# A change to a kernel

A Trainium2 kernel in raw Bass. Each change is traced through the code before it is run; then its result is given, and at the end why.

## The inputs

From the reference program:

~~~python
D_MODEL = 1024
BATCH = 1
SEQ = 512
DEPTH = 2
GRID_W = 64
CTX_LEN = 256
HEAD_DIM = 64
N_HEADS = D_MODEL // HEAD_DIM
A_HEADS = 3 * N_HEADS // 8
A_KV = 2
B_HEADS = N_HEADS // 4
C_HEADS = N_HEADS - A_HEADS - B_HEADS
C_KV = 2
MIX_WIDTH = N_HEADS * HEAD_DIM
WINDOW = 128
A_BLOCK = 128
NA_KH = 8
NA_KW = 16
NA_QCOLS = 16
NA_SLAB = NA_QCOLS + NA_KW
C_BLOCK = 128
FFN_HIDDEN = ((8 * D_MODEL + 3 * 256 - 1) // (3 * 256)) * 256
ROPE_THETA = 10000.0
EPS = 1e-6
NEG_INF = -1e30
_IN_WIDTHS = (A_HEADS * HEAD_DIM, A_KV * HEAD_DIM, A_KV * HEAD_DIM,
              B_HEADS * HEAD_DIM, B_HEADS * HEAD_DIM, B_HEADS * HEAD_DIM,
              C_HEADS * HEAD_DIM, C_KV * HEAD_DIM, C_KV * HEAD_DIM)
IN_WIDTH = sum(_IN_WIDTHS)
IN_SPLIT_POINTS = tuple(int(v) for v in np.cumsum(_IN_WIDTHS)[:-1])
kernel_name = 'hymba_style_diffusion_hybrid_block'
_drawn_inputs = setup_inputs
def setup_inputs(seed: int = 0) -> dict:
    key = jax.random.key(seed)
    ks = jax.random.split(key, 17)
    f32 = jnp.float32
    def nrm(k, shape, s):
        return jax.random.normal(k, shape, f32) * s
    return {
        'x': nrm(ks[0], (BATCH, SEQ, D_MODEL), 1.0),
        'c': nrm(ks[1], (BATCH, D_MODEL), 1.0),
        'ctx': nrm(ks[2], (BATCH, CTX_LEN, D_MODEL), 1.0),
        'c_ctx': nrm(ks[3], (D_MODEL,), 1.0),
        'w_mod': nrm(ks[4], (DEPTH, D_MODEL, 6 * D_MODEL), 0.5 * D_MODEL ** -0.5),
        'b_mod': nrm(ks[5], (DEPTH, 6 * D_MODEL), 0.01),
        'norm_attn': 1.0 + nrm(ks[6], (DEPTH, D_MODEL), 0.01),
        'norm_ffn': 1.0 + nrm(ks[7], (DEPTH, D_MODEL), 0.01),
        'w_in': nrm(ks[8], (DEPTH, D_MODEL, IN_WIDTH), D_MODEL ** -0.5),
        'qk_norm': 1.0 + nrm(ks[9], (DEPTH, 6, HEAD_DIM), 0.01),
        'sink': nrm(ks[10], (DEPTH, A_HEADS), 0.5),
        'rpb': nrm(ks[11], (DEPTH, B_HEADS, 2 * NA_KH - 1, 2 * NA_KW - 1), 0.1),
        'w_out': nrm(ks[12], (DEPTH, MIX_WIDTH, D_MODEL), MIX_WIDTH ** -0.5),
        'w_gate': nrm(ks[13], (DEPTH, D_MODEL, FFN_HIDDEN), D_MODEL ** -0.5),
        'w_up': nrm(ks[14], (DEPTH, D_MODEL, FFN_HIDDEN), D_MODEL ** -0.5),
        'w_down': nrm(ks[15], (DEPTH, FFN_HIDDEN, D_MODEL), FFN_HIDDEN ** -0.5),
    }
def setup_inputs(seed=0):
    import zlib
    import numpy as np
    out = dict(_drawn_inputs(seed))
    spreads = {}
    factors = {'b_mod': 4.519, 'norm_attn': 8.0, 'norm_ffn': 8.0, 'qk_norm': 8.0, 'sink': 8.0, 'rpb': 8.0}
    for name, (base, spread) in spreads.items():
        noise = np.random.default_rng([zlib.crc32(name.encode()), seed]).standard_normal(out[name].shape)
        drawn = base * np.exp(spread * noise) if base else spread * noise
        out[name] = __import__('jax').numpy.asarray(drawn.astype(out[name].dtype))
    for name, factor in factors.items():
        out[name] = (out[name] * factor).astype(out[name].dtype)
    return out
~~~

## The kernel

This version passes the check below. Parts that the changes do not touch are left out, as marked.

~~~python
from contextlib import ExitStack
import numpy as np
import concourse.bass as bass
from concourse import mybir
F32 = mybir.dt.float32
I32 = mybir.dt.int32
F32R = mybir.dt.float32r
F16 = mybir.dt.float16
BF16 = mybir.dt.bfloat16
ALU = mybir.AluOpType
ACT = mybir.ActivationFunctionType
AX_X = mybir.AxisListType.X
P = 128
D = 1024
KT = D // P
LAT, CTX = 512, 256
TOK = LAT + CTX
DEPTH = 2
GRID_W, ROWS = 64, 8
HD = 64
FT = 22
CHUNKS = [8, 8, 6]
# ... lines 23 to 28 left out
N_MOD = 6 * KT
# ... lines 30 to 34 left out
ATTN_MOD = [(0, m) for m in range(MOD_FIRST, FFN_GATE)]
LATE = ([(0, m, 2, 2) for m in range(FFN_GATE, N_MOD, 2)] + [(1, m, 2, 2) for m in range(0, MOD_FIRST, 2)]
# ... lines 37 to 117 left out
    before = [p for p in STEPS[:g] if p["layer"] == s["layer"]][-2:]
# ... lines 119 to 121 left out
    return sum(what(s) for s in STEPS[:g])
# ... lines 123 to 151 left out
def trunk(nc, x, c, ctx, c_ctx, w_mod, b_mod, norm_attn, norm_ffn, w_in, qk_norm, sink, rpb, w_out,
# ... lines 153 to 155 left out
    with ExitStack() as stack:
        at = [(nc.sbuf_base + 63) // 64 * 64]
        def place(name, shape, dt, where=None):
            size = (2 if dt in (F16, BF16) else 4) * int(np.prod(shape[1:]))
            addr = at[0] if where is None else where
            if where is None:
                at[0] += (size + 63) // 64 * 64
            return nc.alloc_sbuf_tensor_at(name, shape, dt, offset=addr)
        def sem(name):
            return stack.enter_context(nc.semaphore(name))
        x_t = place("x_t", [P, KT, TOK], F32)
        raw_w = [place(f"raw_w{i}", [P, 8, P], F32) for i in range(2)]
        split_w = [place(f"split_w{i}", [P, 2, 8, P], F32R) for i in range(2)]
# ... lines 169 to 172 left out
        ones16 = place("ones16", [P, P], BF16)
# ... lines 174 to 183 left out
        score_scale = place("score_scale", [P, 3, DEPTH * 3], F32)
        v_max = place("v_max", [P, DEPTH * 4, 2], F32)
        v_scale = place("v_scale", [P, DEPTH * 4, 2], F32)
        act_scale = place("act_scale", [P, DEPTH, 3], F32)
        act_bound = place("act_bound", [P, 4 * KT], F32)
# ... lines 189 to 194 stand in the diff
        fold = place("fold", [4, 2], F32)
        inv_tok = [place(f"inv_tok{i}", [P, 12], F32) for i in range(2)]
        root_tok = [place(f"root_tok{i}", [P, 12], F32) for i in range(2)]
        sinks = place("sinks", [P, DEPTH * 6], F32)
        mod = place("mod", [P, DEPTH, N_MOD, 2], F32)
        gain = place("gain", [P, DEPTH, 2, KT, 2], F32)
        norm_at = at[0]
# ... lines 202 to 215 left out
        b0 = at[0]
        v = place("v", [P, 64 * 128], F16)
        ks = place("ks", [P, 8, 2, TOK], F16)
        qs = place("qs", [P, 16, TOK], F16)
        window32 = place("window32", [P, 2, P], F32, b0 + 45056)
        inv_row = [place(f"inv_row{i}", [12, P], F32, b0 + 46080 + i * 512) for i in range(2)]
        for i, where in enumerate((a0, b0 + 24576, b0 + 47104, b0)):
# ... lines 223 to 229 stand in the diff
        q_raw = [place(f"q_raw{i}", [P, TOK], F32, c0 + 10240 + i * 3072) for i in range(2)]
        q_sin = place("q_sin", [P, LAT], F32, c0 + 16384)
        q_split = [place(f"q_split{i}", [P, 2, TOK], F16, c0 + 18432 + i * 3072) for i in range(2)]
        scaled = [place(f"scaled{i}", [P, TOK], F32, c0 + 16384 + i * 3072) for i in range(2)]
        scaled_ffn = [place(f"scaled_ffn{i}", [P, TOK], F32, c0 + 8192 + i * 3072) for i in range(2)]
        mod_rows = place("mod_rows", [2, MOD_FIRST * P], F32, c0 + 2048)
        mod_chunk = [place(f"mod_chunk{i}", [P, 8, 2 * P], F32, b0 + 49152 + i * 8192) for i in range(2)]
# ... lines 237 to 242 stand in the diff
        pair_w = [place(f"pair_w{i}", [P, 2, 2, 8, P], F16, where)
                  for i, where in enumerate((b0 + 30720, b0 + 39936, a0 + 24576, a0 + 32768))]
# ... lines 245 to 249 left out
        acc = [stack.enter_context(nc.psum_tensor(f"acc{i}", [P, 1024], F32)) for i in range(2)]
        side = stack.enter_context(nc.psum_tensor("side", [P, 1024], F32))
# ... lines 252 to 259 left out
        raw_in = [sem(f"raw_in{i}") for i in range(2)]
# ... lines 261 to 273 left out
        filled, zeros_set = sem("filled"), sem("zeros_set")
        pair_in = [sem(f"pair_in{i}") for i in range(4)]
# ... lines 276 to 281 stand in the diff
        masks_ready, sinks_ready = sem("masks_ready"), sem("sinks_ready")
        scale_step, rows_ready, scale_ps, scale_ready = sem("scale_step"), sem("rows_ready"), sem("scale_ps"), sem("scale_ready")
# ... lines 284 to 303 left out
        silu_done, prod_done, hid_hi, hid_lo = sem("silu_done"), sem("prod_done"), sem("hid_hi"), sem("hid_lo")
# ... lines 305 to 310 left out
        def u_out(l):
            return u_in(l) + 16 + (len(ATTN_MOD) if l == 0 else 0)
        def u_gate(l, ch):
            return u_out(l) + KT + sum(2 * n + KT for n in CHUNKS[:ch])
        def u_down(l, ch):
            return u_gate(l, ch) + 2 * CHUNKS[ch]
        def u_pair(l, f, s):
            ch = sum(f >= sum(CHUNKS[:c + 1]) for c in range(len(CHUNKS)))
            return u_gate(l, ch) + 2 * (f - sum(CHUNKS[:ch])) + s
        ring = []
        for ll in range(DEPTH):
# ... lines 322 to 329 stand in the diff
        def freed(u):
            r = ring_of[u]
            return ring[r - 2][0] + 1 if r >= 2 else None
        def width(l):
            return TOK if l < DEPTH - 1 else LAT
        def parts(w):
            return [(0, 0, LAT), (1, LAT, TOK)][:1 if w == LAT else 2]
# ... lines 337 to 347 left out
        def _(sp):
# ... lines 349 to 356 left out
            def load_in(l, j):
                u = u_in(l) + j
                for half in range(2):
                    c_ = QKV[j][3][half]
                    sp.dma_start(raw_w[u % 2][:, :, 64 * half:64 * half + 64],
                                 w_in[l, :, c_:c_ + 64].rearrange("(k p) n -> p k n", p=P)
                                 ).then_inc(raw_in[u % 2], 16)
# ... lines 364 to 372 left out
            sp.dma_start(sinks[:, :], bass.AP(sink.tensor, 0, [[0, P], [1, DEPTH * 6]])).then_inc(consts_in, 16)
# ... lines 374 to 377 left out
            sp.dma_start(bias_dram.rearrange("a (b c) -> a b c", c=64), zeros[0:n_rows, :, :].broadcast_to((n_rows, 12, 64))).then_inc(zero_in, 16)
            def load_mod(n):
                ll, m = ATTN_MOD[n]
                u = u_mod(n)
                sp.wait_ge(split_ready, u - 1)
                sp.dma_start(raw_w[u % 2][:, :, :], w_mod[ll, :, P * m:P * m + P].rearrange("(k p) n -> p k n", p=P)
                             ).then_inc(raw_in[u % 2], 16)
# ... lines 385 to 424 left out
            for l in range(DEPTH):
                def load_out(j):
                    u = u_out(l) + j
                    sp.wait_ge(split_ready, ring_of[u] - 1)
                    for half in range(2):
                        rows = raw_w[u % 2][64 * half:64 * half + 64]
                        for k0, n, r0, step in ((0, 3, 192 * half, 64), (3, 2, 384 + 64 * half, 128), (5, 3, 640 + 192 * half, 64)):
                            src = bass.AP(w_out.tensor, (l * D + r0) * D + P * j, [[D, 64], [step * D, n], [1, P]])
                            sp.dma_start(rows[:, k0:k0 + n, :], src).then_inc(raw_in[u % 2], 16)
                for j in range(16):
# ... lines 435 to 440 stand in the diff
                        sp.dma_start(bass.AP(bias_dram.tensor, 1, [[768, n_rows], [49, 16], [1, 31]]),
                                     bass.AP(rpb.tensor, 0, [[31, n_rows], [0, 16], [1, 31]])).then_inc(bias_rows_in, 16)
# ... lines 443 to 468 left out
                sp.wait_ge(unit_done, u_in(l) + 16)
# ... lines 470 to 484 left out
                def load_pair(f):
                    if f < 2:
                        sp.wait_ge(ot_ps, l * KT + 1)
                    elif f < 4:
                        sp.wait_ge(unit_done, u_out(l) + KT)
                    else:
                        sp.wait_ge(pair_ready, 2 * (l * FT + f - 1))
                    for s, w in enumerate((w_gate, w_up)):
# ... lines 493 to 503 stand in the diff
                        load_pair(j - 2)
                for ch, n in enumerate(CHUNKS):
# ... lines 506 to 515 stand in the diff
            sp.wait_ge(out_in, 64)
        @block.gpsimd
        def _(pool):
            pool.memset(ones[:, :], 1.0).then_inc(filled, 1)
            pool.memset(eps[:, :], EPS).then_inc(filled, 1)
            pool.memset(ones16[:, :], 1.0).then_inc(filled, 1)
            pool.memset(zeros[:, :, :], 0.0).then_inc(zeros_set, 1)
            def split(u, n):
                slot = u % 2
                pool.wait_ge(raw_in[slot], landed(u))
                if freed(u):
                    pool.wait_ge(unit_done, freed(u))
                pool.tensor_scalar(split_w[slot][:, 0, 0:n, :], raw_w[slot][:, 0:n, :], 1.0, 0.0,
                                   ALU.mult, ALU.add).then_inc(hi_w, 1)
                pool.wait_ge(hi_w, ring_of[u] + 1)
                pool.tensor_tensor(split_w[slot][:, 1, 0:n, :], raw_w[slot][:, 0:n, :],
                                   split_w[slot][:, 0, 0:n, :].bitcast(F32), ALU.subtract).then_inc(split_ready, 1)
            for l in range(DEPTH):
                def rope_cos(j):
# ... lines 535 to 541 left out
                    pool.tensor_tensor(q_raw[qi % 2][:, 0:LAT], q_n[i % 2][:, :], cos[:, :], ALU.mult).then_inc(q_cos_ready, 1)
# ... lines 543 to 553 left out
                def bias_tables(h, i):
                    if h == 0 and i == 0:
# ... lines 556 to 558 left out
                        pool.wait_ge(unit_done, u_in(l) + 16)
                    if i == 0:
                        pool.tensor_scalar(wide[:, h, :, :], wide[:, h, :, :], score_scale[:, 1, 3 * l + 1:3 * l + 2], 0.0,
                                           ALU.mult, ALU.add).then_inc(bias_x8, 1)
# ... lines 563 to 574 left out
                def take_output(k):
# ... lines 576 to 586 left out
                    if s["local"]:
                        pool.tensor_tensor(o[:, 0:4, s["o"]:s["o"] + HD], o_sum[gk % 2][:, :, :], r, ALU.mult).then_inc(o_ready, 1)
                    else:
                        pool.tensor_tensor(o[:, 4:6, s["o"]:s["o"] + 2 * HD].rearrange("p t (h d) -> p t h d", h=2),
                                           o_sum[gk % 2][:, :, :].rearrange("p (t h) d -> p t h d", h=2),
                                           r.rearrange("p (t h) d -> p t h d", h=2), ALU.mult).then_inc(o_ready, 1)
# ... lines 593 to 615 left out
                def split_pair(f, s):
                    n = 2 * (l * FT + f) + s
                    raw, w = pair_raw[home(f)][:, s, :, :], pair_w[home(f)]
                    pool.wait_ge(weight_hi, n + 1)
                    pool.tensor_scalar(raw, raw, weight_scale[:, 1, 2 * f + s:2 * f + s + 1], 0.0, ALU.mult, ALU.add
                                       ).then_inc(weight_mul, 1)
                    pool.wait_ge(weight_mul, n + 1)
                    pool.tensor_tensor(w[:, s, 1, :, :], raw, w[:, s, 0, :, :], ALU.subtract).then_inc(pair_ready, 1)
                for j in range(1 + l, KT):
                    split(u_out(l) + j, 8)
                split_pair(0, 0)
# ... lines 627 to 646 stand in the diff
            pe.wait_ge(ident_in, 16)
            pe.transpose(small[:, 0:P], rows_v[:, :], ident[:, :])
            pe.transpose(small[:, P:P + N_ROWS], rows_c[:, :], ident[0:N_ROWS, 0:N_ROWS]).then_inc(vec_ps, 1)
# ... lines 650 to 658 left out
            pe.transpose(side[:, 0:N_ROWS], rows_s[:, :], ident[0:N_ROWS, 0:N_ROWS]).then_inc(scale_ps, 1)
# ... lines 660 to 670 left out
            def modulation(n):
# ... lines 672 to 681 left out
                pe.wait_ge(split_ready, ring_of[u] + 1)
# ... lines 683 to 686 left out
                mm.then_inc(unit_done, 1)
# ... lines 688 to 724 left out
            def dense_tile(slot, weights, k, n, moving, w, wait_low=None):
# ... lines 726 to 732 left out
                if k == n - 1:
                    mm.then_inc(unit_done, 1)
            def dense(slot, weights, n, moving, w, each_k=None):
                for k in range(n):
                    if each_k:
                        each_k(k)
                    dense_tile(slot, weights, k, n, moving, w)
# ... lines 740 to 746 left out
            def sum_weights(l, f):
# ... lines 748 to 752 left out
                    pe.wait_ge(filled, 3)
                if f == 0:
# ... lines 755 to 760 stand in the diff
                    pe.wait_ge(vec_ready, 1)
                    first_modulations(0)
# ... lines 763 to 944 left out
                for j in range(KT):
                    u = u_out(l) + j
                    pe.wait_ge(split_ready, ring_of[u] + 1)
# ... lines 948 to 952 left out
                    if j == 0:
                        pe.wait_ge(bound_step, 3 * (l + 1))
                        pe.matmul(mod_ps[:, 2:3], ones[:, :], act_scale[:, l, 0:1], start=True, stop=True).then_inc(bound_ps, 1)
# ... lines 956 to 959 left out
                for ch, n in enumerate(CHUNKS):
                    f0 = sum(CHUNKS[:ch])
                    pe.wait_ge(resid, 32 * l + KT * (ch + 1) - 1)
                    def late_modulation(i):
                        pe.wait_ge(mod_step, sum(LATE_STEPS[:i + 1]))
# ... lines 965 to 973 left out
                    def gate_up(f):
                        n = l * FT + f
                        for s, drained in ((0, silu_done), (1, prod_done)):
# ... lines 977 to 979 left out
                            if s == 1:
                                pe.wait_ge(resid, 32 * l + KT * (ch + 1))
# ... lines 982 to 986 left out
                    for f in range(f0, f0 + n):
                        if f == 0:
                            pe.wait_ge(pair_ready, 2 * (l * FT + 1))
                            if l:
                                pe.wait_ge(silu_done, l * FT)
                                pe.wait_ge(prod_done, l * FT)
                            pe.wait_ge(resid, 32 * l + KT)
                            dense_pair([pair_w[home(0)][:, s, :, :, :] for s in range(2)], act16, width(l), act_tile, act_tile_low)
                        else:
# ... lines 996 to 1001 stand in the diff
                    def hidden_tile(k):
                        if k in (0, n - 1):
                            pe.wait_ge(hid_lo, l * FT + f0 + (n - 1 if k == 0 else n))
                    def last_down(k):
# ... lines 1006 to 1016 stand in the diff
                pe.wait_ge(resid, 32 * DEPTH)
                if t >= 2:
                    pe.wait_ge(y_act if t % 2 == 0 else y_dve, t // 2)
                for k in range(KT):
                    mm = pe.transpose(acc[t % 2][:, P * k:P * k + P], x_t[:, k, P * t:P * t + P], ident[:, :])
                mm.then_inc(y_ps, 1)
        @block.scalar
        def _(sc):
# ... lines 1025 to 1037 left out
            for k in range(0, KT, 2):
                sc.wait_ge(xt_ps, k + 1)
                sc.activation(x_t[:, k, :], acc[0][:, 0:TOK], ACT.Copy).then_inc(xt_act, 1)
            def squares(nu, w, ready, between=None):
                for k in range(KT):
                    if between:
                        between(k)
                    ready(k)
                    if k == 0:
                        if nu % 2:
                            sc.wait_ge(q_normed, N_QK * (nu // 2 + 1))
                        elif nu:
                            sc.wait_ge(scaled_ready, nu * KT)
                    elif k >= 3:
                        sc.wait_ge(ssq_part, nu * N_ADD + k - 2)
                    elif nu % 2:
                        sc.wait_ge(q_ssq, N_QK * (nu // 2 + 1))
                    elif nu:
                        sc.wait_ge(ssq_done, nu)
                    dst = sq[k % 2] if k else inv
                    sc.activation(dst[:, 0:w], x_t[:, k, 0:w], ACT.Square).then_inc(sq_ready, 1)
# ... lines 1059 to 1074 left out
            for l in range(DEPTH):
                def ready(k, l=l):
# ... lines 1077 to 1079 left out
                            sc.wait_ge(filled, 2)
                    else:
                        sc.wait_ge(resid, 32 * l - KT + k + 1)
# ... lines 1083 to 1089 stand in the diff
                    sc.activation(mod_rows[:, 512 * i:512 * i + 512], src, ACT.Copy).then_inc(mod_rows_ready, 1)
                if l == 0:
                    take_rows(0)
# ... lines 1093 to 1106 left out
                def take_row(j):
# ... lines 1108 to 1114 left out
                    sc.activation(inv_row[i % 2][0:n, :], mod_ps[0:n, 32:32 + P], ACT.Copy).then_inc(q_row, 1)
# ... lines 1116 to 1124 left out
                def round_high(j):
# ... lines 1126 to 1132 left out
                    sc.activation(q_split[i % 2][:, 0, 0:w], q_raw[i % 2][:, 0:w], ACT.Copy).then_inc(t_hi, 1)
                for j in range(16):
                    take_root(j - 1)
                    swap_halves(j - 3)
                    if j < 16:
                        kind, t, _, _ = QKV[j]
                        slot = (u_in(l) + j) % 2
                        raw = raw_q[j % 3]
                        w = TOK if kind[0] != "q" else width(l)
                        sc.wait_ge(unit_done, u_in(l) + j + 1)
# ... lines 1143 to 1167 left out
                def softmax(g):
# ... lines 1169 to 1174 left out
                    sc.activation(prob[g % 3][:, 1 - s["sink"]:1 + n], src, ACT.Exp, bias=stat[:, 1, i:i + 1],
                                  scale=score_scale[:, 0, gi:gi + 1], accum_out=stat[:, 2, i:i + 1]).then_inc(exps, 1)
                def take_modulation(n):
                    ps = turned_at[BANK_AT["m", n] % 3]
                    if n < len(ATTN_MOD):
                        sc.wait_ge(unit_done, u_mod(n) + 1)
                    if n:
                        ll, m = ATTN_MOD[n - 1]
# ... lines 1183 to 1185 left out
                    if n < len(ATTN_MOD):
                        sc.activation(mod_row[n % 2][:, :], ps[0:4, 0:P], ACT.Copy).then_inc(mod_row_ready, 1)
                def turned_high(g):
# ... lines 1189 to 1191 left out
                    for c, (a, b) in enumerate(s["chunks"], upto(g, n_chunks)):
                        sc.wait_ge(prob_ps, c + 1)
                        sc.activation(prob_t[g % 4][:, 0, a:b], turned_at[BANK_AT["p", c] % 3][:, 0:b - a], ACT.Copy).then_inc(prob_hi, 1)
# ... lines 1195 to 1221 left out
                def square_pair(f):
                    loads = sum(home(p) == home(f) for p in range(f + 1)) + l * sum(home(p) == home(f) for p in range(FT))
                    for s in range(2):
                        sc.wait_ge(pair_in[home(f)], 32 * loads)
                        if l or f or s:
                            sc.wait_ge(weight_sq, 2 * (l * FT + f) + s)
                        sc.activation(squares_out[:, :], pair_raw[home(f)][:, s, :, :].rearrange("p k n -> p (k n)"), ACT.Square,
                                      accum_out=weight_sum[:, 2 * f + s:2 * f + s + 1]).then_inc(weight_sq, 1)
                def round_pair(f):
                    sc.wait_ge(weight_scaled, l * FT + f + 1)
                    if f >= 4:
                        sc.wait_ge(unit_done, u_pair(l, f - 2, 1) + 1)
                    elif f >= 2:
                        sc.wait_ge(unit_done, u_out(l) + KT)
# ... lines 1236 to 1241 stand in the diff
                    if k in (4, 5):
                        round_pair(k - 4)
                squares(2 * l + 1, w, lambda k: sc.wait_ge(resid, 32 * l + k + 1), first_pairs)
                take_norm_root(2 * l + 1, w)
                shifted(2 * l + 1, l, w)
                def late_chunk(i, part):
                    for h, (which, half) in enumerate(LATE_HALVES):
                        if which != i or half != part:
                            continue
                        ll, m = LATE[i][0], LATE[i][1] + 2 * half
                        if h >= 2:
                            sc.wait_ge(mod_half, h - 1)
                        sc.dma_start(mod_chunk[h % 2][:, :, :],
                                     w_mod[ll, :, P * m:P * (m + 2)].rearrange("(k p) n -> p k n", p=P)
                                     ).then_inc(mod_chunk_in[h % 2], 16)
                for ch, n in enumerate(CHUNKS):
                    f0 = sum(CHUNKS[:ch])
# ... lines 1259 to 1264 stand in the diff
                        sc.activation(silu_g[:, 0:w], acc[0][:, 0:w], ACT.Silu, scale=weight_scale[:, 2, 2 * f:2 * f + 1]
                                      ).then_inc(silu_done, 1)
                        if l == 0 and f in LATE_AT:
                            late_chunk(LATE_AT.index(f), 1)
                        sc.wait_ge(prod_done, l * FT + f + 1)
# ... lines 1270 to 1275 stand in the diff
        @block.vector
        def _(ve):
            def power_of_two(x):
                return ve.tensor_scalar(x.bitcast(I32), x.bitcast(I32), 0x7F800000, None, ALU.bitwise_and)
            ve.wait_ge(vec_ps, 1)
            ve.tensor_copy(vecs[:, :], small[:, 0:P + N_ROWS]).then_inc(vec_ready, 1)
            ve.tensor_reduce(row_max[0:N_ROWS, 0:1], rows_c[:, :], AX_X, ALU.max, apply_absolute_value=True).then_inc(scale_step, 1)
# ... lines 1283 to 1285 left out
            ve.tensor_scalar(row_max[0:N_ROWS, 1:2], row_max[0:N_ROWS, 0:1], 2.0 ** -11, 2.0 ** -30, ALU.mult, ALU.max).then_inc(scale_step, 1)
            ve.wait_ge(scale_step, 3)
            ve.reciprocal(row_max[0:N_ROWS, 2:3], row_max[0:N_ROWS, 1:2]).then_inc(scale_step, 1)
            ve.wait_ge(scale_step, 4)
            ve.wait_ge(filled, 2)
            ve.tensor_scalar(rows_s[:, :], ones[0:N_ROWS, :], row_max[0:N_ROWS, 2:3], None, ALU.mult).then_inc(rows_ready, 1)
            for k in range(1, KT, 2):
                ve.wait_ge(xt_ps, k + 1)
                ve.tensor_copy(x_t[:, k, :], acc[1][:, 0:TOK]).then_inc(xt_dve, 1)
            ve.wait_ge(scale_ps, 1)
            ve.tensor_copy(q_scale[:, :], side[:, 0:N_ROWS]).then_inc(scale_ready, 1)
            def modulations(i):
# ... lines 1298 to 1305 left out
                ve.scalar_tensor_tensor(out=gain[:, 0, 0, k0:k1, :], in0=mod[:, 0, KT + k0:KT + k1, :], scalar=1.0, in1=g,
                                        op0=ALU.add, op1=ALU.mult).then_inc(gain_ready, 1)
                ve.wait_ge(gain_ready, i + 1)
            def gains(l, which):
                m0, n = KT * (1 + 3 * which), 1 if (l, which) == (1, 1) else 2
                g = vecs[:, 64 * l + 48 + KT * which:64 * l + 56 + KT * which].rearrange("p (m a) -> p m a", a=1).broadcast_to((P, KT, n))
                ve.scalar_tensor_tensor(out=gain[:, l, which, :, 0:n], in0=mod[:, l, m0:m0 + KT, 0:n], scalar=1.0, in1=g,
                                        op0=ALU.add, op1=ALU.mult).then_inc(gain_ready, 1)
# ... lines 1314 to 1347 left out
            def normed(nu, l, w):
# ... lines 1349 to 1358 left out
                def lo(k):
                    ve.wait_ge(h_hi, nu * KT + k + 1)
                    for b, a0_, a1_ in parts(w):
                        high = rounded[:, 0, k, a0_:a1_]
# ... lines 1363 to 1382 left out
            def residual(slot, xk, l, gate_tile, w):
                for b, a0_, a1_ in parts(w):
                    i = ve.scalar_tensor_tensor(out=xk[:, a0_:a1_], in0=acc[slot][:, a0_:a1_], scalar=gate_tile[:, b:b + 1],
                                                in1=xk[:, a0_:a1_], op0=ALU.mult, op1=ALU.add)
                i.then_inc(resid, 1)
            for l in range(DEPTH):
# ... lines 1389 to 1419 left out
                def norm_tile(j):
# ... lines 1421 to 1430 left out
                    raw = raw_q[j % 3]
# ... lines 1432 to 1516 left out
                def turned_low(g):
                    s = STEPS[g]
                    for c, (a, b) in enumerate(s["chunks"], upto(g, n_chunks)):
                        ve.wait_ge(prob_hi, c + 1)
                        ve.tensor_tensor(prob_t[g % 4][:, 1, a:b], turned_at[BANK_AT["p", c] % 3][:, 0:b - a], prob_t[g % 4][:, 0, a:b],
                                         ALU.subtract).then_inc(prob_lo, 1)
                def sum_outputs(k):
# ... lines 1524 to 1526 left out
                    ve.reciprocal(stat[:, 3, i:i + 4], stat[:, 2, i:i + 4]).then_inc(r_denom, 1)
# ... lines 1528 to 1560 left out
                ve.tensor_reduce(act_scale[:, l, 0:1], act_bound[:, 0:2 * nb * KT], AX_X, ALU.add).then_inc(bound_step, 1)
                def scale_activations():
                    ve.wait_ge(bound_ps, l + 1)
                    back, scale = act_scale[:, l, 1:2], act_scale[:, l, 2:3]
                    ve.tensor_scalar(act_bound[:, 0:1].bitcast(I32), mod_ps[:, 2:3].bitcast(I32), 24, 23, ALU.logical_shift_right,
                                     ALU.logical_shift_left).then_inc(act_scaled, 1)
                    ve.wait_ge(act_scaled, 5 * l + 1)
                    ve.tensor_scalar(back, act_bound[:, 0:1], 2.0 ** 50, 2.0 ** -63, ALU.mult, ALU.max).then_inc(act_scaled, 1)
                    ve.wait_ge(act_scaled, 5 * l + 2)
                    ve.reciprocal(scale, back).then_inc(act_scaled, 1)
                    ve.wait_ge(act_scaled, 5 * l + 3)
                    ve.tensor_scalar(ffn_gain, ffn_gain, scale, None, ALU.mult).then_inc(act_scaled, 1)
                    ve.tensor_scalar(ffn_shift, ffn_shift, scale, None, ALU.mult).then_inc(act_scaled, 1)
                def scale_weights(f):
                    n, cols = l * FT + f, slice(2 * f, 2 * f + 2)
                    ve.wait_ge(weight_ps, n + 1)
                    ve.tensor_scalar(weight_bits[:, :].bitcast(I32), mod_ps[:, 0:2].bitcast(I32), 24, 23, ALU.logical_shift_right,
                                     ALU.logical_shift_left).then_inc(scale_bits, 1)
                    ve.wait_ge(scale_bits, n + 1)
                    ve.tensor_scalar(weight_scale[:, 0, cols], weight_bits[:, :], 2.0 ** 50, 2.0 ** -63, ALU.mult, ALU.max
                                     ).then_inc(scale_back, 1)
# ... lines 1582 to 1587 stand in the diff
                    if m in (3, 4):
                        i = ve.scalar_tensor_tensor(out=act[:, 1, m, 0:LAT].rearrange("p (r c) -> p c r", r=ROWS),
                                                    in0=(side, acc[1])[m % 2][:, 0:LAT].rearrange("p (c r) -> p c r", r=ROWS), scalar=vs,
                                                    in1=act[:, 0, m, 0:LAT].rearrange("p (r c) -> p c r", r=ROWS).bitcast(F32),
                                                    op0=ALU.mult, op1=ALU.subtract)
# ... lines 1593 to 1599 left out
                for j in range(KT):
                    ve.wait_ge(unit_done, u_out(l) + j + 1)
# ... lines 1602 to 1610 left out
                for ch, n in enumerate(CHUNKS):
                    f0 = sum(CHUNKS[:ch])
                    def product(f):
                        n = l * FT + f
                        if n:
# ... lines 1616 to 1628 stand in the diff
                        ve.tensor_tensor(mod[:, ll, m:m + tiles, 0:streams], small[:, 0:4].rearrange("p (a b) -> p a b", b=streams),
                                         vecs[:, 64 * ll + m:64 * ll + m + tiles].rearrange("p (m a) -> p m a", a=1
                                                                                            ).broadcast_to((P, tiles, streams)),
                                         ALU.add).then_inc(mod_late, 1)
                    def late_modulation(i):
# ... lines 1634 to 1636 left out
                        for h, (which, half) in enumerate(LATE_HALVES):
# ... lines 1638 to 1640 left out
                            for k in range(KT):
                                for b in range(streams):
# ... lines 1643 to 1650 left out
                                    else:
                                        s = ve.scalar_tensor_tensor(**kw, in1=kw["out"], op0=ALU.mult, op1=ALU.add)
                                    s.then_inc(mod_step, 1)
                            ve.wait_ge(mod_step, step + 1)
# ... lines 1655 to 1660 stand in the diff
                            late_modulation(LATE_AT.index(f))
                    if l == 0 and ch == 0:
                        ve.wait_ge(mod_late, N_LATE_GATE)
# ... lines 1664 to 1670 stand in the diff
                                add_late(len(LATE) - 3 + j // 2)
                            if j == 4:
                                ve.wait_ge(mod_late, len(LATE))
                                gains(1, 0)
                                gains(1, 1)
# ... lines 1676 to 1682 stand in the diff
N_ROWS = 2 * KT + DEPTH * 6
N_VECS = 4 + 3 * DEPTH
# ... lines 1685 to 1722 left out
~~~

## The check

Each version is built for the chip and then run in the instruction-level simulator with its race detector on. The run must end, and the outputs must be finite and agree with the reference within bounds. A version can fail by a data race, a semaphore race, a deadlock, NaN or inf, wrong values, a read of memory that it has not written, or a refusal by the build. The simulator fills memory that was never written with NaN and refuses most reads of bytes that still belong to an earlier tile.

## Change 1, to the kernel above

~~~diff
--- before.py
+++ after.py
@@ -189,6 +189,13 @@
         weight_sum = place("weight_sum", [P, 2 * FT], F32)
         weight_bits = place("weight_bits", [P, 2], F32)
         weight_scale = place("weight_scale", [P, 3, 2 * FT], F32)
+        prod_scale = place("prod_scale", [P, FT], F32)
+        hid_scale = place("hid_scale", [P, FT], F32)
+        hid_share = place("hid_share", [P, 8], F32)
+        hid_top = place("hid_top", [P, 2], F32)
+        down_sum = place("down_sum", [P, 4], F32)
+        down_scale = place("down_scale", [P, 3], F32)
+        down_gate = place("down_gate", [P, 4, 2], F32)
         vecs = place("vecs", [P, P + N_ROWS], F32)
         silu_c = place("silu_c", [P, 2 * KT], F32)
         silu4 = place("silu4", [P, KT, 4], F32R)
@@ -223,7 +230,7 @@
             mod_start[i] = place(f"mod_start{i}", [P, 8, 4 * P], F32, where)
         c0 = at[0]
         o = place("o", [P, 6, D], F32)
-        hidden = place("hidden", [P, 2, 8, TOK], F32R, b0)
+        hidden = place("hidden", [P, 2, 8, TOK], F16, b0)
         tokens = place("tokens", [P, 6, D], F32, b0)
         raw_q = [place(f"raw_q{i}", [P, TOK], F32, (c0, c0 + 3072, b0 + 40960)[i]) for i in range(3)]
         q_n = [place(f"q_n{i}", [P, LAT], F32, c0 + 6144 + i * 2048) for i in range(2)]
@@ -237,6 +244,9 @@
         mod_acc = [place(f"mod_acc{i}", [P, 4 * P], F32, c0 + 6144 + i * 2048) for i in range(2)]
         silu_g = place("silu_g", [P, TOK], F32, c0)
         prod = place("prod", [P, TOK], F32, c0 + 3072)
+        down_raw = [place(f"down_raw{i}", [P, 8, P], F32, b0 + 24576 + 4096 * i) for i in range(2)] + raw_w
+        down_w = [place(f"down_w{i}", [P, 2, 8, P], F16, b0 + 32768 + 4096 * i) for i in range(4)]
+        squares_down = place("squares_down", [P, 8 * P], BF16, norm_at + 2 * 4 * TOK)
         squares_out = place("squares_out", [P, 8 * P], BF16, c0 + 22528)
         pair_raw = [place(f"pair_raw{i}", [P, 2, 8, P], F32, where)
                     for i, where in enumerate((b0, b0 + 15360, a0 + 40960, c0 + 14336))]
@@ -276,6 +286,10 @@
         weight_sq, weight_ps, scale_bits, weight_scaled = sem("weight_sq"), sem("weight_ps"), sem("scale_bits"), sem("weight_scaled")
         weight_hi, weight_mul, pair_ready = sem("weight_hi"), sem("weight_mul"), sem("pair_ready")
         scale_back = sem("scale_back")
+        hid_scaled, hid_step = sem("hid_scaled"), sem("hid_step")
+        down_in = [sem(f"down_in{i}") for i in range(4)]
+        down_sq, down_ps, down_bits, down_step = sem("down_sq"), sem("down_ps"), sem("down_bits"), sem("down_step")
+        down_scaled, down_hi, down_ready = sem("down_scaled"), sem("down_hi"), sem("down_ready")
         bound_step, bound_ps, act_scaled = sem("bound_step"), sem("bound_ps"), sem("act_scaled")
         hi_w, split_ready, unit_done = sem("hi_w"), sem("split_ready"), sem("unit_done")
         vec_ps, vec_ready, silu_c_ready = sem("vec_ps"), sem("vec_ready"), sem("silu_c_ready")
@@ -322,8 +336,11 @@
             ring += [(u_in(ll) + j, 2) for j in range(16)]
             ring += [(u_mod(n), 1) for n in range(len(ATTN_MOD) if ll == 0 else 0)]
             ring += [(u_out(ll) + j, 6) for j in range(KT)]
-            ring += [(u_down(ll, ch) + j, 1) for ch in range(len(CHUNKS)) for j in range(KT)]
         ring_of = {u: r for r, (u, _) in enumerate(ring)}
+        def n_down(l, ch, j):
+            return (l * len(CHUNKS) + ch) * KT + j
+        def u_of_down(r):
+            return u_down(r // (len(CHUNKS) * KT), r // KT % len(CHUNKS)) + r % KT
         def landed(u):
             r = ring_of[u]
             return 16 * sum(loads for _, loads in ring[r % 2:r + 1:2])
@@ -435,6 +452,8 @@
                     u = u_in(l) + j
                     if u >= 2:
                         sp.wait_ge(split_ready, ring_of[u] - 1)
+                        if l and j < 2:
+                            sp.wait_ge(down_ready, n_down(l - 1, len(CHUNKS) - 1, KT - 2 + u % 2) + 1)
                         load_in(l, j)
                     if u == 2:
                         sp.wait_ge(zero_in, 16)
@@ -493,11 +512,15 @@
                         sp.dma_start(pair_raw[home(f)][:, s, :, :],
                                      w[l, :, f * P:f * P + P].rearrange("(k p) n -> p k n", p=P)).then_inc(pair_in[home(f)], 16)
                 def load_down(ch, j):
-                    u, n, f0 = u_down(l, ch) + j, CHUNKS[ch], sum(CHUNKS[:ch])
-                    sp.wait_ge(split_ready, ring_of[u] - 1)
-                    sp.dma_start(raw_w[u % 2][:, 0:n, :],
+                    r, n, f0 = n_down(l, ch, j), CHUNKS[ch], sum(CHUNKS[:ch])
+                    if r >= 4:
+                        sp.wait_ge(down_ready, r - 3)
+                    if ch == 0 and j == 0:
+                        sp.wait_ge(split_ready, ring_of[u_out(l) + KT - 1] + 1)
+                        sp.wait_ge(unit_done, u_pair(l, 1, 1) + 1)
+                    sp.dma_start(down_raw[r % 4][:, 0:n, :],
                                  w_down[l, f0 * P:(f0 + n) * P, P * j:P * j + P].rearrange("(k p) n -> p k n", p=P)
-                                 ).then_inc(raw_in[u % 2], 16)
+                                 ).then_inc(down_in[r % 4], 16)
                 for j in range(0 if l == 0 else 2, KT):
                     load_out(j)
                     if j in (2, 3):
@@ -506,10 +529,15 @@
                     f0 = sum(CHUNKS[:ch])
                     for f in range(f0 + 2, f0 + n):
                         load_pair(f)
-                    for j in range(KT):
+                        if f == f0 + n - 2:
+                            for j in range(3):
+                                load_down(ch, j)
+                    load_down(ch, 3)
+                    if f0 + n < FT:
+                        load_pair(f0 + n)
+                        load_pair(f0 + n + 1)
+                    for j in range(4, KT):
                         load_down(ch, j)
-                        if j < 2 and f0 + n < FT:
-                            load_pair(f0 + n + j)
             for t in range(4):
                 sp.wait_ge(y_act if t % 2 == 0 else y_dve, t // 2 + 1)
                 sp.dma_start(out[0, P * t:P * t + P, :], tokens[:, t, :]).then_inc(out_in, 16)
@@ -627,20 +655,23 @@
                 split_pair(0, 1)
                 split_pair(1, 0)
                 split_pair(1, 1)
+                def split_down(ch, j):
+                    r, n = n_down(l, ch, j), CHUNKS[ch]
+                    pool.wait_ge(down_hi, r + 1)
+                    pool.tensor_tensor(down_w[r % 4][:, 1, 0:n, :], down_raw[r % 4][:, 0:n, :], down_w[r % 4][:, 0, 0:n, :],
+                                       ALU.subtract).then_inc(down_ready, 1)
                 for ch, n in enumerate(CHUNKS):
                     f0 = sum(CHUNKS[:ch])
                     for f in range(f0 + 2, f0 + n):
                         split_pair(f, 0)
                         split_pair(f, 1)
-                    for j in range(KT):
-                        split(u_down(l, ch) + j, n)
-                        if f0 + n == FT:
-                            continue
-                        if j == 0:
-                            split_pair(f0 + n, 0)
-                            split_pair(f0 + n, 1)
-                        if j in (1, 2):
-                            split_pair(f0 + n + 1, j - 1)
+                    split_down(ch, 0)
+                    for j in range(1, KT):
+                        if f0 + n < FT and j in (1, 2):
+                            split_pair(f0 + n + j - 1, 0)
+                        split_down(ch, j)
+                        if f0 + n < FT and j in (1, 2):
+                            split_pair(f0 + n + j - 1, 1)
         @block.tensor
         def _(pe):
             pe.wait_ge(vecs_in, N_VECS * 16)
@@ -755,6 +786,12 @@
                     pe.wait_ge(act_scaled, 5 * l + 1)
                 high = weight_sum[:, 2 * f:2 * f + 2].bitcast(BF16)[:, 1:4:2]
                 pe.matmul(mod_ps[:, 0:2], ones16[:, :], high, start=True, stop=True).then_inc(weight_ps, 1)
+            def sum_down(r):
+                pe.wait_ge(down_sq, r + 1)
+                if r:
+                    pe.wait_ge(down_bits, r)
+                high = down_sum[:, r % 4:r % 4 + 1].bitcast(BF16)[:, 1:2]
+                pe.matmul(side[:, 0:1], ones16[:, :], high, start=True, stop=True).then_inc(down_ps, 1)
             for l in range(DEPTH):
                 if l == 0:
                     pe.wait_ge(silu_c_ready, 1)
@@ -996,6 +1033,8 @@
                             gate_up(f)
                         if f + 2 < FT:
                             sum_weights(l, f + 2)
+                        if f >= f0 + n - 3:
+                            sum_down(n_down(l, ch, f - (f0 + n - 3)))
                         if l == 0 and f - 2 in LATE_AT:
                             late_modulation(LATE_AT.index(f - 2))
                     pe.wait_ge(silu_done, l * FT + f0 + n)
@@ -1006,11 +1045,16 @@
                         if k == n - 1:
                             sum_first_squares(2 * l + 2, TOK)
                     for j in range(KT):
-                        u = u_down(l, ch) + j
-                        pe.wait_ge(split_ready, ring_of[u] + 1)
+                        r = n_down(l, ch, j)
+                        pe.wait_ge(down_ready, r + 1)
                         pe.wait_ge(resid, 32 * l + KT * (ch + 1) + j - 1)
+                        def down_tile(k):
+                            if j == 0:
+                                hidden_tile(k)
+                            if k == n - 1 and j + 3 < KT:
+                                sum_down(r + 3)
                         last = l < DEPTH - 1 and ch == len(CHUNKS) - 1 and j == KT - 1
-                        dense(u % 2, split_w[u % 2], n, hidden, width(l), last_down if last else hidden_tile)
+                        dense(u_of_down(r) % 2, down_w[r % 4], n, hidden, width(l), last_down if last else down_tile)
                         if l == 0 and ch == len(CHUNKS) - 1 and j in (1, 3):
                             late_modulation(len(LATE) - 2 + j // 2)
             for t in range(4):
@@ -1083,7 +1127,7 @@
                 if l == 0:
                     sc.wait_ge(filled, 2)
                 sc.activation(root_first[:, :], eps[:, 0:1], ACT.Sqrt)
-                squares(2 * l, TOK, ready)
+                squares(2 * l, TOK, ready, last_downs if l else None)
                 def take_rows(i):
                     sc.wait_ge(mod_start_done, i + 1)
                     src = acc[1][0:2, 512:1024] if i == 1 else small[0:2, :]
@@ -1236,6 +1280,24 @@
                     for s in range(2):
                         sc.activation(pair_w[home(f)][:, s, 0, :, :], pair_raw[home(f)][:, s, :, :], ACT.Copy,
                                       scale=weight_scale[:, 1, 2 * f + s:2 * f + s + 1]).then_inc(weight_hi, 1)
+                def square_down(ch, j, l=l):
+                    r, n = n_down(l, ch, j), CHUNKS[ch]
+                    sc.wait_ge(down_in[r % 4], 16 * (r // 4 + 1))
+                    if r:
+                        sc.wait_ge(down_sq, r)
+                    sc.activation(squares_down[:, 0:n * P], down_raw[r % 4][:, 0:n, :].rearrange("p k n -> p (k n)"), ACT.Square,
+                                  accum_out=down_sum[:, r % 4:r % 4 + 1]).then_inc(down_sq, 1)
+                def round_down(ch, j, l=l):
+                    r, n = n_down(l, ch, j), CHUNKS[ch]
+                    sc.wait_ge(down_scaled, r + 1)
+                    if r >= 4:
+                        sc.wait_ge(unit_done, u_of_down(r - 4) + 1)
+                    sc.activation(down_w[r % 4][:, 0, 0:n, :], down_raw[r % 4][:, 0:n, :], ACT.Copy).then_inc(down_hi, 1)
+                def last_downs(k):
+                    if k >= 1 and k + 2 < KT:
+                        round_down(len(CHUNKS) - 1, k + 2)
+                    if k + 3 < KT:
+                        square_down(len(CHUNKS) - 1, k + 3)
                 def first_pairs(k):
                     if k in (1, 2):
                         square_pair(k - 1)
@@ -1259,6 +1321,8 @@
                     for f in range(f0, f0 + n):
                         if f + 2 < FT:
                             square_pair(f + 2)
+                        if f >= f0 + n - 3:
+                            square_down(ch, f - (f0 + n - 3))
                         if l == 0 and f in LATE_AT:
                             late_chunk(LATE_AT.index(f), 0)
                         sc.wait_ge(unit_done, u_pair(l, f, 0) + 1)
@@ -1270,6 +1334,12 @@
                         sc.activation(hidden[:, 0, f - f0, 0:w], prod[:, 0:w], ACT.Copy).then_inc(hid_hi, 1)
                         if f + 2 < FT:
                             round_pair(f + 2)
+                        if f >= f0 + n - 3:
+                            round_down(ch, f - (f0 + n - 3))
+                    if ch < len(CHUNKS) - 1 or l == DEPTH - 1:
+                        for j in range(3, KT):
+                            square_down(ch, j)
+                            round_down(ch, j)
             for t in range(0, 4, 2):
                 sc.wait_ge(y_ps, t + 1)
                 sc.activation(tokens[:, t, :], acc[0][:, :], ACT.Copy).then_inc(y_act, 1)
@@ -1582,6 +1652,41 @@
                     ve.wait_ge(scale_back, n + 1)
                     ve.tensor_scalar(weight_scale[:, 2, cols], weight_scale[:, 0, cols], act_scale[:, l, 1:2], None, ALU.mult)
                     ve.reciprocal(weight_scale[:, 1, cols], weight_scale[:, 0, cols]).then_inc(weight_scaled, 1)
+                    ve.wait_ge(weight_scaled, n + 1)
+                    ve.tensor_scalar(prod_scale[:, f:f + 1], weight_scale[:, 1, 2 * f:2 * f + 1], act_scale[:, l, 2:3], 2.0 ** -43,
+                                     ALU.mult, ALU.mult)
+                    ve.scalar_tensor_tensor(out=hid_scale[:, f:f + 1], in0=weight_scale[:, 2, 2 * f:2 * f + 1], scalar=2.0 ** 43,
+                                            in1=weight_scale[:, 2, 2 * f + 1:2 * f + 2], op0=ALU.mult, op1=ALU.mult
+                                            ).then_inc(hid_scaled, 1)
+                def share_hidden(ch):
+                    f0, n, i = sum(CHUNKS[:ch]), CHUNKS[ch], l * len(CHUNKS) + ch
+                    rho = hid_scale[:, f0:f0 + n]
+                    ve.wait_ge(hid_scaled, l * FT + f0 + n)
+                    ve.tensor_scalar(rho, rho, 2.0 ** -100, None, ALU.max).then_inc(hid_step, 1)
+                    ve.wait_ge(hid_step, 4 * i + 1)
+                    ve.tensor_reduce(hid_top[:, 0:1], rho, AX_X, ALU.max).then_inc(hid_step, 1)
+                    ve.wait_ge(hid_step, 4 * i + 2)
+                    ve.reciprocal(hid_top[:, 1:2], hid_top[:, 0:1]).then_inc(hid_step, 1)
+                    ve.wait_ge(hid_step, 4 * i + 3)
+                    ve.tensor_scalar(hid_share[:, 0:n], rho, hid_top[:, 1:2], None, ALU.mult).then_inc(hid_step, 1)
+                def scale_down(ch, j):
+                    r, n = n_down(l, ch, j), CHUNKS[ch]
+                    ve.wait_ge(down_ps, r + 1)
+                    ve.tensor_scalar(down_scale[:, 0:1].bitcast(I32), side[:, 0:1].bitcast(I32), 24, 23, ALU.logical_shift_right,
+                                     ALU.logical_shift_left).then_inc(down_bits, 1)
+                    ve.wait_ge(down_bits, r + 1)
+                    ve.tensor_scalar(down_scale[:, 1:2], down_scale[:, 0:1], 2.0 ** 50, 2.0 ** -63, ALU.mult, ALU.max
+                                     ).then_inc(down_step, 1)
+                    ve.wait_ge(down_step, 2 * r + 1)
+                    ve.tensor_scalar(down_gate[:, r % 4, :], mod[:, l, 5 * KT + j, :], down_scale[:, 1:2], hid_top[:, 0:1],
+                                     ALU.mult, ALU.mult)
+                    ve.reciprocal(down_scale[:, 2:3], down_scale[:, 1:2]).then_inc(down_step, 1)
+                    ve.wait_ge(down_step, 2 * r + 2)
+                    ve.wait_ge(hid_step, 4 * (l * len(CHUNKS) + ch + 1))
+                    raw = down_raw[r % 4][:, 0:n, :]
+                    ve.scalar_tensor_tensor(out=raw, in0=raw, scalar=down_scale[:, 2:3],
+                                            in1=hid_share[:, 0:n].rearrange("p (k a) -> p k a", a=1).broadcast_to((P, n, P)),
+                                            op0=ALU.mult, op1=ALU.mult).then_inc(down_scaled, 1)
                 for m in range(KT):
                     vs = v_scale[:, 4 * l + O_V[m], 1:2]
                     ve.wait_ge(ot_hi, l * KT + m + 1)
@@ -1616,13 +1721,13 @@
                             ve.wait_ge(hid_lo, n)
                         ve.wait_ge(unit_done, u_pair(l, f, 1) + 1)
                         ve.wait_ge(silu_done, n + 1)
-                        ve.scalar_tensor_tensor(out=prod[:, 0:w], in0=acc[1][:, 0:w], scalar=weight_scale[:, 2, 2 * f + 1:2 * f + 2],
+                        ve.scalar_tensor_tensor(out=prod[:, 0:w], in0=acc[1][:, 0:w], scalar=prod_scale[:, f:f + 1],
                                                 in1=silu_g[:, 0:w], op0=ALU.mult, op1=ALU.mult).then_inc(prod_done, 1)
                         if f + 2 < FT:
                             scale_weights(f + 2)
                         ve.wait_ge(hid_hi, n + 1)
                         ve.tensor_tensor(hidden[:, 1, f - f0, 0:w], prod[:, 0:w],
-                                         hidden[:, 0, f - f0, 0:w].bitcast(F32), ALU.subtract).then_inc(hid_lo, 1)
+                                         hidden[:, 0, f - f0, 0:w], ALU.subtract).then_inc(hid_lo, 1)
                     def add_late(i):
                         ll, m, tiles, streams = LATE[i]
                         ve.wait_ge(mod_sum, i + 1)
@@ -1655,6 +1760,10 @@
                             ve.sem_inc(mod_half, 1)
                     for f in range(f0, f0 + n):
                         product(f)
+                        if f == f0 + n - 3:
+                            share_hidden(ch)
+                        if f >= f0 + n - 3:
+                            scale_down(ch, f - (f0 + n - 3))
                         if l == 0 and f - 2 in LATE_AT:
                             add_late(LATE_AT.index(f - 2))
                         if l == 0 and f in LATE_AT:
@@ -1664,7 +1773,9 @@
                     if ch == len(CHUNKS) - 1 and l < DEPTH - 1:
                         for j in range(KT):
                             ve.wait_ge(unit_done, u_down(l, ch) + j + 1)
-                            residual(j % 2, x_t[:, j, :], l, mod[:, l, 5 * KT + j, :], w)
+                            residual(j % 2, x_t[:, j, :], l, down_gate[:, n_down(l, ch, j) % 4, :], w)
+                            if j + 3 < KT:
+                                scale_down(ch, j + 3)
                             if 1 <= j < KT - 1:
                                 add_square(2 * l + 2, j, w)
                             if j in (2, 4):
@@ -1676,7 +1787,9 @@
                         continue
                     for j in range(KT):
                         ve.wait_ge(unit_done, u_down(l, ch) + j + 1)
-                        residual(j % 2, x_t[:, j, :], l, mod[:, l, 5 * KT + j, :], w)
+                        residual(j % 2, x_t[:, j, :], l, down_gate[:, n_down(l, ch, j) % 4, :], w)
+                        if j + 3 < KT:
+                            scale_down(ch, j + 3)
             for t in range(1, 4, 2):
                 ve.wait_ge(y_ps, t + 1)
                 ve.tensor_copy(tokens[:, t, :], acc[1][:, :]).then_inc(y_dve, 1)
~~~

### Trace

**Step 1: the hunks in order.**
- Seven new SBUF arrays: `prod_scale`, `hid_scale`, `hid_share`, `hid_top`, `down_sum`, `down_scale`, `down_gate [P,4,2]`.
- `hidden` becomes F16 at b0.
- `down_raw` (two at b0+24576, two being `raw_w`), `down_w` at b0+32768, and `squares_down` at norm_at+6144.
- New semaphores; down units leave `ring`; `n_down` and `u_of_down` added.
- SP: `load_in` gains a wait; `load_down` moves to `down_in`; load order changes.
- Pool: `split_down` replaces `split`, interleaved with pairs.
- PE: `sum_down` into `side[:,0:1]`; down matmuls use `down_w[r % 4]`.
- ACT: `square_down`, `round_down`, `last_downs`.
- DVE: `prod_scale`/`hid_scale`, `share_hidden`, `scale_down`; `product` and `residual` take new scalars.

**Step 2: do the b0 placements collide?** `hidden` is 2·8·768·2 = 24576 bytes, ending where `down_raw[0]` begins. Two raw slots end at 32768; four `down_w` slots of 4096 end at 49152, where `mod_chunk` begins. `pair_w` 0 and 1 (b0+30720, b0+39936) lie underneath; `load_down(0, 0)` waits `unit_done, u_pair(l, 1, 1) + 1`, past the last use of pair 1, provided homes 0 and 1 serve only f = 0 and 1 (the body of `home` is left out; the waits in `load_pair` fit that). `hidden[:,1,2]` starts at 12288 + 2·1536 = 15360, exactly at `pair_raw1`, and is written at f = 2. The layout closes on printed lines.

**Step 3: raw_w handover.** r % 4 = 2, 3 use `raw_w`. For l = 0, `load_down(0, 0)` waits for the last `u_out` split. For l = 1, `load_in(1, 0)` waits `down_ready` for j = 6, whose r = 22 gives slot 2, that is `raw_w[0]`; j = 1 takes j = 7, slot 3. Ring length per layer 0 is 16 + ATTN_MOD + 8, and `down_ready` is raised by Pool, the last reader. Ordered.

**Step 4: down_in and down_sum reuse.** r = 4 waits `down_ready ≥ 1`, so slot 0 has been split. `square_down` waits 16·(r//4+1), and the next load into that slot cannot start before r−4 is ready, so no partial count mixes. `down_sum[r % 4]` is rewritten after `round_down(r-4)` has waited on `down_scaled`, which follows the matmul. That holds too.

**Step 5: side bank.** `sum_down(r)` waits `down_bits ≥ r`, so DVE's read of r−1 is complete before the next write. Every matmul has start and stop set, so no old bits matter. By dense j = 7, where `sum_first_squares` starts, `down_ready` of r = 7 implies the last `side` read is done. Which bank that helper uses is left out.

**Step 6: deadlock at the end of layer 0.** PE's dense j = 0 issues `sum_down(r+3)` before its last tile; it needs `square_down(2, 3)`, which ACT performs in `last_downs(0)`, before `ready(0)`. DVE then does `residual` 0 and `scale_down` 3; ACT's `last_downs(1)` rounds 3 and squares 4; PE's j = 1 consumes the latter. A middle trip, k = 3: round 5 needs `scale_down` 5, done after `residual` 2; square 6 needs load 6, after split 2. Last: `last_downs(4)` squares 7 and k = 5 rounds it. `last_downs` at l = 1 still binds the l = 0 functions, since they are redefined later in the body and carry `l=l`. No cycle.

**Step 7: chunk body order.** At ch 0, f = 5, ACT squares pair 7 and down 0, PE sums both, DVE's `product(5)` scales pair 7, then `share_hidden` needs `hid_scaled ≥ 8`: exactly eight done. SP issues down 0 to 2 after pair 6, then pair 7. Load of down 0 waits only for earlier units, so pair 7 is not stuck. Pool alternates pairs 8, 9 with downs 0 to 2 in ACT's rounding order (round 8 at f = 6 before round_down 1). This runs.

**Step 8: `squares_down`.** It lies 6144 bytes into the norm area, and is written between the Square instructions of `squares(2)`. What else stands there (`sq`, `inv` or other) is in lines left out; no finding.

**Step 9: same-engine reads.** The Trainium skill's Vector page warns that a same-engine read after write needs a semaphore. `prod_scale[f]` is written in `product(f-2)`; `product(f)` waits `hid_lo`, raised by a later DVE instruction, and DVE is FIFO. `hid_top` is read in `scale_down` after `hid_step` 4i+3. `down_gate` is read after `unit_done` of a unit that depends on `down_scaled`, issued later. Each closes.

**Step 10: who writes what `down_gate` reads, layer 0?** `scale_down` reads `mod[:, l, 5 * KT + j, :]`, both streams. Layer 0's gate is `(0, m, 2, 2) for m in range(FFN_GATE, N_MOD, 2)`. If FFN_GATE is 40, this is four entries, all added by f = 7, because `mod_late, N_LATE_GATE` is waited there. `add_late` fires at distinct f, so entry 0 is in by f = 4 and entry 1 by f = 5; j = 0 is read at f = 5, j = 2 at f = 7. Written in time, both columns.

**Step 11: the same read at layer 1.** Does anything write `mod[:, 1, 40 + j, 1]`? `ATTN_MOD` is layer 0 only. Printed `LATE` gives layer 1 two streams for m < MOD_FIRST only; the rest is left out. Count it: each `add_late` yields at most four columns (`small[:, 0:4]`). In the loop it fires at `f - 2 in LATE_AT`, so at most 20 times, plus two at j = 2 and 4: at most 22 entries, 88 columns. `mod_start` holds four chunks of four tiles, so MOD_FIRST is 16. Layer 0's gate takes 16 columns and layer 1's first 16 tiles take 32, leaving 40 for 32 tiles. Two streams would need 64. So the rest of layer 1 is one stream, consistent with `n = ... 1 if (l, which) == (1, 1) else 2` in `gains`.

The old `residual` passed the slice but read only `gate_tile[:, b:b + 1]` for b in `parts(LAT)`, that is b = 0. The new `ve.tensor_scalar(down_gate[:, r % 4, :], mod[:, l, 5 * KT + j, :], ...)` reads column 1 as well. `mod` has its own address, so no earlier buffer filled those bytes, and no printed line clears it.

**Step 12: forecast.** Layer 0 looks clean on the printed lines. The first fault met is layer 1, f = 5, `scale_down(0, 0)`: a DVE read of `mod[:, 1, 40, 1]`, never written, on every schedule. The NaN would land in an unused column of `down_gate`, so outputs would stay right, but the read itself is refused. A NaN report is the nearest alternative label.

Verdict before the run: it reads memory that it has not written, or goes out of bounds (chance of passing: 14 in 100).

### Result

The version read memory that it had not written, or went out of bounds.

~~~text
RuntimeError: Attempt to read data for sbuf tensor mod_93 (id: 50) accessed memory that's partially uninitialized
~~~

## Trying a fix

Step 11 found this fault. The message's `mod_93` is the tensor `mod`, and "partially uninitialized" fits a two-column slice whose second column layer 1 never wrote. `scale_down` must read only the columns that `residual` uses, those that `parts(width(l))` names.

~~~diff
--- before.py
+++ after.py
@@ -1679,5 +1679,6 @@
                                      ).then_inc(down_step, 1)
                     ve.wait_ge(down_step, 2 * r + 1)
-                    ve.tensor_scalar(down_gate[:, r % 4, :], mod[:, l, 5 * KT + j, :], down_scale[:, 1:2], hid_top[:, 0:1],
+                    streams = len(parts(width(l)))
+                    ve.tensor_scalar(down_gate[:, r % 4, 0:streams], mod[:, l, 5 * KT + j, 0:streams], down_scale[:, 1:2], hid_top[:, 0:1],
                                      ALU.mult, ALU.mult)
                     ve.reciprocal(down_scale[:, 2:3], down_scale[:, 1:2]).then_inc(down_step, 1)
~~~

Layer 0 keeps both columns; layer 1 reads and writes column 0 alone, which is also all that `residual` takes there. No count, address or wait changes. The risk is a second fault hidden so far: the run may not have reached the later chunks of layer 1, and the bank of `side` and the neighbours of `squares_down` rest on left-out lines. A pass is still the likelier outcome. Chance of passing: 80 in 100.

The patched version passed the check.

The run confirms that the narrower slice suffices for the check; the patched version was not run on a chip. The patch cures the fault by removing the read, adds no order and gives up nothing of the change. The words "layer 1 never wrote" rest on the left-out part of `LATE`: the patch alters only the read of column 1 at layer 1, so the runs show that this column of some gate tile was unwritten, and no more.

## Why change 1 failed

The rule is the check's own: a DVE read of memory that the version has not written is refused. Before the change, `residual` was handed the whole slice but read `gate_tile[:, b:b + 1]` only for each b in `parts(w)`; the precomputation lost that restriction. By the code, the extra product lands in a column that `residual` does not read at l = 1, so on a chip it would be a dead value (not run).

The trace in hindsight. The trace forecast the right kind of failure; the message names `mod`, but neither the tile nor the f that step 12 gives. Step 11 decided it, by asking who writes column 1 of layer 1's gate and seeing that the old `residual` read only b = 0.

Step 11's count does not force "So the rest of layer 1 is one stream": 40 columns for 32 tiles would allow 8 two-stream tiles and 24 one-stream tiles (16 + 24 = 40), and the `gains` line speaks only for the scale tiles. The rest of `LATE` is left out; the message and the repair show only that column 1 of some layer 1 gate tile was unwritten, which is all the failure needs.

Step 5 is false in "`down_ready` of r = 7": in the last chunk of layer 0, j = 7 is r = 23, waited as `down_ready` 24. The order claimed still holds.

Step 7's "in ACT's rounding order" is inexact: Pool runs `split_down(ch, 1)` between the two halves of pair 8, while ACT rounds both halves before down 1. Pool only waits there for work that does not need the second half of pair 8, so no cycle follows.

Step 9's "written in `product(f-2)`" holds for f of 2 and more only; columns 0 and 1 of `prod_scale` are written by calls of `scale_weights` in lines left out.

Step 10 rests on FFN_GATE being 40. Step 2's "closes on printed lines" is too strong, since `home` and some lines among the placements are left out. Steps 5 and 8 left the squares helper's bank and the norm area unseen. The patched version keeps those lines and passed.

To carry over. When a per-stream scalar that was read one column at a time is precomputed as a whole slice, check for each layer which columns were ever written, and either cut the new operand to the columns its consumer uses or have the other columns written first.
